# A change to a kernel

A Trainium2 kernel in Tile. Each change is traced through the code before it is run; then its result is given, and at the end why.

## The inputs

From the reference program:

~~~python
D_MODEL = 2048
BATCH = 1
SEQ = 128
DEPTH = 4
DEC_BATCH = 1
DEC_SEQ = 256
PAST_LEN = 128
GRID_W = 64
N_MIXERS = 3
HEAD_DIM = 128
EPS = 1e-6
NEG_INF = -1e30
ROPE_THETA = 10000.0
WIN_HEADS = D_MODEL // HEAD_DIM
WIN_KV_HEADS = WIN_HEADS // 4
WIN_WIDTH = WIN_HEADS * HEAD_DIM
WIN_KV_WIDTH = WIN_KV_HEADS * HEAD_DIM
WINDOW = 128
BLOCK = 128
NAT_HEADS = D_MODEL // HEAD_DIM
NAT_WIDTH = NAT_HEADS * HEAD_DIM
NAT_ROWS = 8
NAT_COLS = 16
NAT_QCOLS = 16
NAT_KCOLS = NAT_QCOLS + NAT_COLS
GMLP_WIDTH = 2 * D_MODEL
GMLP_GROUPS = 16
CHUNK = 128
kernel_name = 'hybrid_diffusion_prefix_step'
_drawn_inputs = setup_inputs
def setup_inputs(seed: int = 0) -> dict:
    key = jax.random.key(seed)
    ks = iter(jax.random.split(key, 32))
    nrm = lambda shape: jax.random.normal(next(ks), shape, jnp.float32)
    n_win, n_nat, n_gm = _n_of_kind(0), _n_of_kind(1), _n_of_kind(2)
    d = D_MODEL
    return {
        'x_prompt': nrm((BATCH, SEQ, d)),
        'x_sample': nrm((DEC_BATCH, DEC_SEQ, d)),
        'cache_win_k': nrm((DEC_BATCH, n_win, PAST_LEN, WIN_KV_HEADS, HEAD_DIM)),
        'cache_win_v': nrm((DEC_BATCH, n_win, PAST_LEN, WIN_KV_HEADS, HEAD_DIM)),
        'cache_nat_k': nrm((DEC_BATCH, n_nat, PAST_LEN, NAT_HEADS, HEAD_DIM)),
        'cache_nat_v': nrm((DEC_BATCH, n_nat, PAST_LEN, NAT_HEADS, HEAD_DIM)),
        'c': nrm((DEC_BATCH, d)),
        'c_ctx': nrm((d,)),
        'norm_g': 1.0 + 0.02 * nrm((DEPTH, d)),
        'w_ada': nrm((DEPTH, d, 3 * d)) * (0.2 * d ** -0.5),
        'b_ada': 0.02 * nrm((DEPTH, 3 * d)),
        'win_w_in': nrm((n_win, d, 2 * WIN_WIDTH + 2 * WIN_KV_WIDTH)) * d ** -0.5,
        'win_q_norm': 1.0 + 0.02 * nrm((n_win, HEAD_DIM)),
        'win_k_norm': 1.0 + 0.02 * nrm((n_win, HEAD_DIM)),
        'win_sink': nrm((n_win, WIN_HEADS)),
        'win_w_out': nrm((n_win, WIN_WIDTH, d)) * WIN_WIDTH ** -0.5,
        'nat_w_in': nrm((n_nat, d, 4 * NAT_WIDTH)) * d ** -0.5,
        'nat_q_norm': 1.0 + 0.02 * nrm((n_nat, HEAD_DIM)),
        'nat_k_norm': 1.0 + 0.02 * nrm((n_nat, HEAD_DIM)),
        'nat_rel_bias': 0.5 * nrm((n_nat, NAT_HEADS, 2 * NAT_ROWS - 1, 2 * NAT_COLS - 1)),
        'nat_w_out': nrm((n_nat, NAT_WIDTH, d)) * NAT_WIDTH ** -0.5,
        'gmlp_w_in': nrm((n_gm, d, 3 * GMLP_WIDTH)) * d ** -0.5,
        'gmlp_ln_g': 1.0 + 0.02 * nrm((n_gm, GMLP_WIDTH)),
        'gmlp_ln_b': 0.02 * nrm((n_gm, GMLP_WIDTH)),
        'gmlp_w_s': nrm((n_gm, GMLP_GROUPS, CHUNK, CHUNK)) * CHUNK ** -0.5,
        'gmlp_b_s': 1.0 + 0.02 * nrm((n_gm, GMLP_GROUPS, CHUNK)),
        'gmlp_w_out': nrm((n_gm, GMLP_WIDTH, d)) * GMLP_WIDTH ** -0.5,
    }
def setup_inputs(seed=0):
    import zlib
    import numpy as np
    out = dict(_drawn_inputs(seed))
    spreads = {}
    factors = {'cache_win_k': 8.0,
     'cache_win_v': 8.0,
     'cache_nat_k': 8.0,
     'cache_nat_v': 8.0,
     'norm_g': 2.816,
     'win_q_norm': 8.0,
     'win_k_norm': 2.699,
     'win_sink': 64.0,
     'win_w_out': 3.019,
     'nat_q_norm': 8.0,
     'nat_k_norm': 2.992,
     'nat_rel_bias': 8.0,
     'nat_w_out': 4.09,
     'gmlp_ln_g': 8.0,
     'gmlp_ln_b': 8.0,
     'gmlp_b_s': 8.0}
    for name, (base, spread) in spreads.items():
        noise = np.random.default_rng([zlib.crc32(name.encode()), seed]).standard_normal(out[name].shape)
        drawn = base * np.exp(spread * noise) if base else spread * noise
        out[name] = __import__('jax').numpy.asarray(drawn.astype(out[name].dtype))
    for name, factor in factors.items():
        out[name] = (out[name] * factor).astype(out[name].dtype)
    return out
~~~

## The kernel

This version passes the check below. Parts that the changes do not touch are left out, as marked.

~~~python
from itertools import chain
import concourse.bass as bass
import concourse.tile as tile
from concourse import mybir
from concourse.masks import make_identity
F32 = mybir.dt.float32
F32R = mybir.dt.float32r
BF16 = mybir.dt.bfloat16
AF = mybir.ActivationFunctionType
ALU = mybir.AluOpType
AX = mybir.AxisListType
P = 128
T = 384
D = 2048
EPS = 1e-6
NEG = -1e30
NR, NH, NL = 4, 3, 3
ADA_SLACK = 1.2
HEAD_GAP = (3, 4, 4, 3)
WO_AT = (5, 10)
MAIN_CP = (2, 3)
R_AT = (1, 3, 5, 6, 8, 9, 11, 12)
TAIL = 2
PE_ADA = {1: (4, 5, 6, 7), 2: (6, 7), 3: (6, 7)}
CUT = (4, 7, 10)
RD, PD = 5, 2
NPAIR, NXP = 9, 4
def _bcast(ap, axis, n):
    a = [list(x) for x in ap.ap]
    a.insert(axis, [0, n])
    return bass.AP(ap.tensor, ap.offset, a)
class _Eng:
    def __init__(self, rec, name):
        self._r, self._n = rec, name
    def __getattr__(self, op):
        def f(*a, **k):
            self._r.ops.append((self._n, op, a, k))
        return f
class Rec:
    def __init__(self, nc):
        self.real, self.ops = nc, []
        for e in ("tensor", "vector", "scalar", "gpsimd", "sync"):
            setattr(self, e, _Eng(self, e))
    def emit(self):
        for e, op, a, k in self.ops:
            getattr(getattr(self.real, e), op)(*a, **k)
class Net:
    def __init__(self, tc, pool, psum, dram, a):
        self.tc, self.nc, self.a = tc, Rec(tc.nc), a
        self.pe_t = self.dve_t = self.act_t = self.slot_t = 0.0
        self.lr = {}
        def t(name, cols, dt=F32):
            return pool.tile([P, cols], dt, name=name, tag=name)
        self.pool, self.seq = pool, 0
        self.hH, self.hL = t("hH", 16 * T, F32R), t("hL", 16 * T, F32R)
        self.pm, self.px = list(range(NPAIR)), []
        self.xt = [None] * NXP
        self.raw = [t(f"raw{i}", 1024) for i in range(NR)]
        self.H = [t(f"H{i}", 1024, F32R) for i in range(NH)]
        self.L = [t(f"L{i}", 1024, F32R) for i in range(NL)]
        self.araw = [None, None]
        self.cbc = t("cbc", 2048)
        self.qT = t("qT", 2 * T, F32R)
        self.aux = t("aux", 1536)
        self.junk = t("junk", 1024, BF16)
        self.ident = t("ident", P)
        self.identR = t("identR", P, F32R)
        self.ones = t("ones", P)
        self.mask = t("mask", 256, F32R)
        self.sel = t("sel", 4)
        self.spad = t("spad", 64)
        self.sT = t("sT", 32)
        self.normg = t("normg", 64)
        self.bada = t("bada", 192)
        self.sink = t("sink", 32)
        self.gk, self.gq = t("gk", P), t("gq", P)
        self.ada = [t(f"ada{i}", 96) for i in range(2)]
        self.accA = t("accA", 32)
        self.Av = [t(f"Av{i}", 32) for i in range(2)]
        self.st = [t(f"st{i}", 12) for i in range(6)]
        self.st_i = 0
        self.sm = [t(f"sm{i}", 24) for i in range(2)]
        self.cqs = [t(f"cq{i}", 12) for i in range(4)]
        self.c12 = t("c12", 12)
        self.bn = t("bn", 3 * 8 * 6)
        self.mv = t("mv", 6)
        self.bk = [psum.tile([P, 512], F32, name=f"bk{i}", tag=f"bk{i}") for i in range(8)]
        self.srow = dram.tile([2, D], F32, name="srow", tag="srow")
        self.xs = dram.tile([P, 16 * T], F32, name="xs", tag="xs")
        self.misc = []
        self.headq, self.heads, self.head_gap = [], [], 99
        self.heads_done = 0
        self.convq, self.conv_limit, self.conv_done, self.burst = [], 0, 0, 1
        self.ada_half, self.ada_wait, self.ada_hold = -1, 0, False
        self.units, self.uw, self.ua, self.ur, self.nd, self.pos = [], 0, 0, 0, 0, 0
        self.r_done = self.r_bank = None
    @staticmethod
    def _n(ap):
        n = 1
        for s in ap.shape[1:]:
            n *= s
        return n
    def dma(self, out, in_):
        self.nc.sync.dma_start(out, in_)
    def _v(self, cost):
        self.dve_t = max(self.dve_t, self.slot_t) + cost
    def mm(self, out, lhsT, rhs, start, stop, **kw):
        self.pe_t += max(self._n(rhs) * (4 if rhs.dtype == F32 else 1), 128) / 2400 + 0.003
        self.nc.tensor.matmul(out, lhsT, rhs, start=start, stop=stop, **kw)
    def mm3(self, out, aH, aL, bH, bL, start, stop):
        self.mm(out, aH, bH, start, False)
        self.mm(out, aH, bL, False, False)
        self.mm(out, aL, bH, False, stop)
    def trR(self, out, in_):
        self.pe_t += 0.057
        self.nc.tensor.transpose(out.bitcast(F32R), in_, self.identR)
    def vtt(self, out, in0, in1, op):
        self._v(self._n(out) / 960 + 0.07)
        self.nc.vector.tensor_tensor(out=out, in0=in0, in1=in1, op=op)
    def vts(self, out, in0, s1, s2, op0, op1=None):
        self._v(self._n(out) / 1920 + 0.13)
        if op1 is None:
            self.nc.vector.tensor_scalar(out=out, in0=in0, scalar1=s1, scalar2=None, op0=op0)
        else:
            self.nc.vector.tensor_scalar(out=out, in0=in0, scalar1=s1, scalar2=s2, op0=op0, op1=op1)
    def vstt(self, out, in0, s, in1, op0, op1):
        self._v(self._n(out) / 960 + 0.13)
        self.nc.vector.scalar_tensor_tensor(out=out, in0=in0, scalar=s, in1=in1, op0=op0, op1=op1)
    def vttr(self, out, in0, in1, op0, op1, scalar, acc):
        self._v(self._n(out) / 960 + 0.13)
        self.nc.vector.tensor_tensor_reduce(out=out, in0=in0, in1=in1, op0=op0, op1=op1, scale=1.0,
                                            scalar=scalar, accum_out=acc)
    def vcopy(self, out, in_):
        self._v(self._n(out) / 960 + 0.07)
        self.nc.vector.tensor_copy(out, in_)
    def vmax(self, out, in_):
        self._v(self._n(in_) / 960 + 0.07)
        self.nc.vector.tensor_reduce(out=out, in_=in_, op=ALU.max, axis=AX.X)
    def act(self, out, in_, f=AF.Copy, **kw):
        self.act_t = max(self.act_t, self.slot_t) + self._n(in_) / 1190 + (0.25 if kw else 0.1)
        self.nc.scalar.activation(out, in_, f, **kw)
    def ev(self, out, in_):
        if self.act_t <= self.dve_t:
            self.act(out, in_)
        else:
            self.vcopy(out, in_)
    def split(self, h, l, src):
        self.act(h, src)
        self.vtt(l, src, h.bitcast(F32), ALU.subtract)
    def pow(self, out, in_):
        n = self._n(out)
        self.nc.gpsimd.tensor_tensor(out=out, in0=in_, in1=self.c12[:, :n], op=ALU.pow)
    def new(self, tag, cols, dt=F32):
        self.seq += 1
        return self.pool.tile([P, cols], dt, name=f"{tag}_{self.seq}", tag=tag)
    def palloc(self, pref="m", dt=F32):
        for p in ((self.px, self.pm) if pref == "x" else (self.pm, self.px)):
            if p:
                i = p.pop(0)
                return i, self.new(f"pair{i}", 1536, dt)
        raise RuntimeError("no pair free")
    def prel(self, pr):
        i = pr[0]
        (self.pm if i < NPAIR else self.px).append(i)
    def scratch(self):
        a, b, c, d = (self.new(n, 896) for n in ("Pt", "PH", "PTH", "PLT"))
        self.S, self.rbc = d[:, :T], d[:, T:2 * T]
        self.sqs, self.diag = (b[:, :T], c[:, 512:896]), b[:, T:2 * T]
        self.htmp = [a[:, :T], a[:, T:2 * T], b[:, :T]]
        self.arow = c[:, :256]
    def xc(self, b):
        return self.xt[b // 4][:, b % 4 * T:(b % 4 + 1) * T]
    def stat(self):
        self.st_i = (self.st_i + 1) % len(self.st)
        return self.st[self.st_i]
    def gbank(self):
        self.g_i = (self.g_i + 1) % len(self.gl)
        if self.gl[self.g_i] == self.r_bank:
            self.g_i = (self.g_i + 1) % len(self.gl)
        return self.bk[self.gl[self.g_i]]
    def abank(self):
        self.a_i = (self.a_i + 1) % len(self.al)
        return self.bk[self.al[self.a_i]]
    def banks(self, g, a):
        self.gl, self.al, self.g_i, self.a_i = g, a, -1, -1
    def start_stream(self, units):
        self.units = units
        self.idx, cnt = [], {"w": 0, "a": 0}
        for k, _ in units:
            k = "a" if k == "a" else "w"
            self.idx.append(cnt[k])
            cnt[k] += 1
        self.at = {q: [i for i, (k, _) in enumerate(units) if k == q] for q in "war"}
        self.freed, self.a_used = [False] * cnt["w"], 0
        self.at_a, self.a_last = {}, {}
        self.prepped = 0
    def a_place(self, n):
        if n < 64:
            n = n % 12
            return (f"pair{n}", 1536) if n < 8 else (("araw0", "araw1", "ck", "cv")[n - 8], 1024)
        n %= 11
        return (f"pair{n}", 1536) if n < 9 else (("ck", "cv")[n - 9], 1024)
    def slot(self, i):
        return self.at_a[i][:, :1024] if self.units[i][0] == "a" else self.raw[self.idx[i] % NR]
    def dma_upto(self, n):
        while self.nd <= n and self.nd < len(self.units):
            k, m = self.units[self.nd][0], self.idx[self.nd]
            if k != "a" and m >= NR and not self.freed[m - NR]:
                break
            if k == "a":
                tag, cols = self.a_place(m)
                if self.a_last.get(tag, -1) >= self.a_used:
                    break
                self.a_last[tag] = m
                self.at_a[self.nd] = self.new(tag, cols)
            self.dma(self.slot(self.nd), self.units[self.nd][1])
            self.nd += 1
    def prep(self, upto):
        while self.prepped <= upto and self.prepped < len(self.at["w"]):
            j = self.at["w"][self.prepped]
            if self.nd <= j:
                self.dma_upto(j)
            if self.nd <= j:
                return
            w = self.prepped
            self.split(self.H[w % NH], self.L[w % NL], self.slot(j))
            self.lr[w] = self.dve_t
            self.freed[self.idx[j]] = True
            self.prepped += 1
    def ahead(self, w):
        ws = self.at["w"]
        self.dma_upto(ws[min(w + RD, len(ws) - 1)])
    def take(self, pd=PD):
        w = self.uw
        self.uw += 1
        self.pos = self.at["w"][w] + 1
        self.slot_t = self.pe_t
        self.ahead(w)
        self.prep(w + pd)
        assert self.prepped > w
        self.ahead(w)
        self.pe_t = max(self.pe_t, self.lr[w])
        return self.H[w % NH], self.L[w % NL]
    def take_raw(self, k):
        n = self.ua if k == "a" else self.ur
        i = self.at[k][n]
        self.ahead(self.prepped - 1)
        self.dma_upto(i)
        assert self.nd > i
        if k == "a":
            self.ua += 1
        else:
            self.ur += 1
        return i, self.slot(i)
    def raw_done(self, i):
        if self.units[i][0] == "a":
            self.a_used += 1
        else:
            self.freed[self.idx[i]] = True
    def bg(self):
        self.step_r()
        self.step_heads()
        if max(self.dve_t, self.act_t) < self.pe_t + 2:
            self.step_misc()
        self.step_conv()
        self.step_ada()
    def step_misc(self):
        for g in list(self.misc):
            try:
                next(g)
            except StopIteration:
                self.misc.remove(g)
    def spawn(self, g):
        try:
            next(g)
        except StopIteration:
            return
        self.misc.append(g)
    def step_heads(self):
        self.head_gap += 1
        for g in list(self.heads):
            try:
                next(g)
            except StopIteration:
                self.heads.remove(g)
                self.heads_done += 1
        if self.headq and self.head_gap >= HEAD_GAP[self.ada_layer] and self.headq[0][0]():
            g = self.headq.pop(0)[1]()
            next(g)
            self.heads.append(g)
            self.head_gap = 0
    def step_conv(self, burst=0):
        n, burst = 0, burst or self.burst
        while self.convq and n < burst and self.conv_done < self.conv_limit:
            ready, src = self.convq[0]
            if not ready():
                return
            self.convq.pop(0)
            c = self.conv_done % 16
            self.split(self.hH[:, c * T:(c + 1) * T], self.hL[:, c * T:(c + 1) * T], src())
            self.conv_done += 1
            n += 1
    def force(self, what, cond):
        n = 0
        while not cond():
            n += 1
            assert n < 400, what
            self.step_heads()
            self.step_misc()
            if what == "conv":
                self.step_conv(8)
    @staticmethod
    def dve_chunks(l):
        return 16 - 2 * len(PE_ADA[l]) - (2 * len(MAIN_CP) if l == 1 else 0)
    def ada_plan(self):
        self.aseq = []
        segs = [(0, 2)] + [(l, p) for l in (1, 2, 3) for p in range(3)]
        for s, (l, p) in enumerate(segs):
            if p == 2:
                nbs = [32 + c for c in range(16)]
            else:
                nbs = [part * 16 + c for c in range(8 * p, 8 * p + 8) for part in range(2) if c < self.dve_chunks(l)]
            for n, half in enumerate((0, 1) if s % 2 == 0 else (1, 0)):
                self.aseq += [(l, p, nb, i, half, n) for i, nb in enumerate(nbs)]
        self.ada_at = self.ada_dma = 0
    def ada_fetch(self):
        while self.ada_dma < min(self.ada_at + 2, len(self.aseq)):
            l, _, nb, _, half, _ = self.aseq[self.ada_dma]
            self.araw[self.ada_dma % 2] = self.new(f"araw{self.ada_dma % 2}", 1024)
            self.dma(self.araw[self.ada_dma % 2], self.a["w_adaT"][l, nb, half])
            self.ada_dma += 1
    def ada_one(self):
        l, p, nb, i, half, second = self.aseq[self.ada_at]
        if half != self.ada_half:
            self.ada_half = half
            for cond in range(2):
                self.dma(self.cbc[:, cond * 1024:(cond + 1) * 1024],
                         self.srow[cond:cond + 1, half * 1024:(half + 1) * 1024].to_broadcast([P, 1024]))
            self.ada_wait = 1
            return
        r = self.araw[self.ada_at % 2]
        for cond in range(2):
# ... lines 343 to 345 left out
            else:
                init, out = self.bada[:, l * 48 + nb:l * 48 + nb + 1], acc
            self.vttr(self.junk, r, self.cbc[:, cond * 1024:(cond + 1) * 1024], ALU.mult, ALU.add, init, out)
        self.ada_at += 1
    def step_ada(self):
        if self.ada_at >= len(self.aseq) or self.ada_hold:
            return
        self.ada_fetch()
        if self.ada_wait > 0:
            self.ada_wait -= 1
            return
        l, p = self.aseq[self.ada_at][:2]
        if l > self.ada_layer + 1 or (self.ada_layer == 0 and (l, p) == (1, 2)):
            return
        if self.dve_t + 2.4 <= self.pe_t + ADA_SLACK:
            self.ada_one()
    def ada_need(self, l, p):
        while self.ada_at < len(self.aseq) and self.aseq[self.ada_at][:2] <= (l, p):
            self.ada_fetch()
            self.ada_one()
    def mod(self, l, p, cond, c):
        col = cond * 48 + p * 16 + c
        return self.ada[l % 2][:, col:col + 1]
    def make_A(self, l, c0=0, n=16):
        ada = self.ada[l % 2].rearrange("p (c m) -> p c m", c=2)
        av = self.Av[l % 2].rearrange("p (c m) -> p c m", c=2)
        g = _bcast(self.normg[:, l * 16 + c0:l * 16 + c0 + n], 1, 2)
        self.vstt(av[:, :, c0:c0 + n], ada[:, :, 16 + c0:16 + c0 + n], 1.0, g, ALU.add, ALU.mult)
    def setup(self):
        nc, a = self.nc, self.a
        self.scratch()
        craw, th = self.arow[:, :32], self.arow[:, 32:64]
        self.dma(craw, a["cT"])
        for i in range(NXP):
            self.xt[i] = self.new(f"pair{NPAIR + i}", 1536)
            self.dma(self.xt[i], a["xT"][:, i * 1536:(i + 1) * 1536])
        self.dma_upto(10)
        nc.scalar.dma_start(self.sel, a["sel"])
        self.act(th, craw, AF.Tanh, scale=0.5)
        make_identity(nc.real, self.ident)
        nc.vector.memset(self.ones, 1.0)
        nc.vector.memset(self.c12, -0.5)
        self.vstt(th, th, 1.0, craw, ALU.add, ALU.mult)
        self.vts(self.sT, th, 0.5, None, ALU.mult)
        self.pad_s()
        nc.scalar.dma_start(self.normg, a["normg"])
        nc.scalar.dma_start(self.bada, a["bada"])
    def pad_s(self):
        self.nc.vector.memset(self.spad, 0.0)
        self.vcopy(self.spad.rearrange("p (k m) -> p k m", m=32)[:, :, 0:2],
                   self.sT[:, :4].rearrange("p (k m) -> p k m", m=2))
    def setup2(self, step):
        crow, rtmp = self.cbc, self.aux
        if step == 0:
            self.dma(crow[0:2, :], self.a["crow"])
            self.dma(self.sink, bass.AP(self.a["sink"].tensor, 0, [[0, P], [1, 32]]))
            self.act(self.identR, self.ident)
        elif step < 3:
            r = crow[0:2, (step - 1) * 1024:step * 1024]
            self.act(rtmp[0:2, :1024], r, AF.Tanh, scale=0.5)
            self.vstt(rtmp[0:2, :1024], rtmp[0:2, :1024], 1.0, r, ALU.add, ALU.mult)
            self.vts(r, rtmp[0:2, :1024], 0.5, None, ALU.mult)
        elif step == 3:
            self.dma(self.srow, crow[0:2, :])
    def ssq(self, b, last):
        if b == 0:
            self.act(self.S, self.xc(b), AF.Square)
        else:
            self.sq = self.sqs[b % 2]
            self.act(self.sq, self.xc(b), AF.Square)
            if not last:
                self.vtt(self.S, self.S, self.sq, ALU.add)
    def rstd1(self, bank):
        st, st2 = self.stat(), self.stat()
        for n, src in enumerate((self.S, self.sq)):
            for t in range(3):
                self.mm(bank[:, t:t + 1], src[:, t * P:(t + 1) * P], self.ones[:, 0:1], n + t == 0, n + t == 3,
                        skip_group_check=True)
        self.vts(st[:, :3], bank[:, :3], 1.0 / D, EPS, ALU.mult, ALU.add)
        self.pow(st2[:, :3], st[:, :3])
        self.rst = st2
    def rstd2(self, bank):
        for t in range(3):
            d = self.diag[:, t * P:(t + 1) * P]
            self.vts(d, self.ident, self.rst[:, t:t + 1], None, ALU.mult)
            self.mm(bank[:, t * P:(t + 1) * P], self.ones, d, t == 0, t == 2, skip_group_check=True)
        self.act(self.rbc, bank[:, :T])
        self.rbank = bank
    def h_step(self, l, c, p):
        if c is not None:
            tmp = self.htmp[c % 3]
            self.vtt(tmp, self.xc(c), self.rbc if c > 1 else self.rbank[:, :T], ALU.mult)
            av = self.Av[l % 2]
            parts = [(lo, hi, av[:, k * 16 + c:k * 16 + c + 1], self.mod(l, 0, k, c)) for k, lo, hi in ((0, 0, P), (1, P, T))]
            if c % 2 == 0:
                for lo, hi, s, b in parts:
                    self.vts(tmp[:, lo:hi], tmp[:, lo:hi], s, b, ALU.mult, ALU.add)
        if p is not None:
            h = self.hH[:, p * T:(p + 1) * T]
            self.act(h, self.htmp[p % 3])
        if c is not None and c % 2:
            for lo, hi, s, b in parts:
                self.act(tmp[:, lo:hi], tmp[:, lo:hi], AF.Identity, scale=s, bias=b)
        if p is not None:
            self.vtt(self.hL[:, p * T:(p + 1) * T], self.htmp[p % 3], h.bitcast(F32), ALU.subtract)
    def h_ahead(self, l, load=None):
        self.ada_hold = True
        def step(c):
            if c == 8 and self.dve_chunks(l) > 8:
                self.ada_need(l, 1)
                self.make_A(l, 8, self.dve_chunks(l) - 8)
            if c <= 16:
                self.h_step(l, c if c < 16 else None, c - 1 if c else None)
        for c in range(3):
            step(c)
        def pre(j):
            if j in (1, 3):
                self.outs(j // 2)
            if j == 3 and load:
                load()
            step(2 * j + 3)
            step(2 * j + 4)
            if j == 6:
                self.ada_hold = False
            if j == 7:
                self.px = list(range(NPAIR, NPAIR + NXP))
        return pre
    def a_unit(self, bank, H, L, c0, start, stop):
        for j in range(8):
            c = c0 + j
            hh, hl = self.hH[:, c * T:(c + 1) * T], self.hL[:, c * T:(c + 1) * T]
            w = slice(j * P, (j + 1) * P)
            self.mm(bank[:, :T], H[:, w], hh, start and j == 0, False)
            self.mm(bank[:, :T], H[:, w], hl, False, False)
            self.mm(bank[:, :T], L[:, w], hh, False, stop and j == 7)
    def b_unit(self, bk3, H, L, k):
        for j in range(2):
            c = 2 * k + j
            w = slice(j * 512, (j + 1) * 512)
            for t in range(3):
                o = c * T + t * P
                self.mm3(bk3[t], self.hH[:, o:o + P], self.hL[:, o:o + P], H[:, w], L[:, w], c == 0, c == 15)
    def a_blocks(self, n, last=False):
        banks = [self.gbank() for _ in range(n)]
        for p in range(2):
            for i in range(n):
                H, L = self.take()
                self.a_unit(banks[i], H, L, p * 8, p == 0, p == 1)
                if p == 0:
                    if last and i == n - 1:
                        self.conv_limit, self.burst = 8, 4
                    self.bg()
                else:
                    yield banks[i]
    def b_block(self, pre=None):
        bk3 = [self.gbank() for _ in range(3)]
        for k in range(8):
            H, L = self.take()
            if pre:
                pre(k)
            self.b_unit(bk3, H, L, k)
            if k < 7:
                self.bg()
        return bk3
    def x_load(self, l, b):
        i = NPAIR + b // 4
        if b % 4 == 0:
            self.force("xpair", lambda: i in self.px)
            self.px.remove(i)
            self.xt[b // 4] = self.new(f"pair{i}", 1536)
        src = self.a["xT"] if l == 0 else self.xs
        self.dma(self.xc(b), src[:, b * T:(b + 1) * T])
    def w_out(self, l, parts, pairs):
        last = l == 3
        lag = []
        def store(b):
            self.dma((self.a["y"] if last else self.xs)[:, b * T:(b + 1) * T], self.xc(b))
        def flush():
            for b in lag:
                if b < 15 or last:
                    store(b)
                if not last:
                    self.ssq(b, b == 15)
            lag.clear()
        banks = self.bk[4:6]
        def units(n0, n1):
            for n in range(n0, n1):
                c, u = divmod(n, 8)
                self.pe_ada_unit(banks[c], u, *self.take_raw("a"))
                if n == 7:
                    self.act(self.arow, banks[0][:, :256])
        for b in range(3):
            self.x_load(l, b)
        for p in range(parts):
            self.force("conv", lambda: self.conv_done >= 8 * p + 8)
            self.burst = 1
            if p == parts - 1:
                for i in pairs:
                    self.prel(i)
                assert len(self.pm) == NPAIR, self.pm
                self.scratch()
            for b in range(16):
                H, L = self.take()
                if p == 0 and b < 13:
                    self.x_load(l, b + 3)
                flush()
                bank = self.gbank()
                self.a_unit(bank, H, L, (p % 2) * 8, True, True)
                for cond, lo, hi in ((0, 0, P), (1, P, T)):
                    xs = self.xc(b)[:, lo:hi]
                    self.vstt(xs, bank[:, lo:hi], self.mod(l, 2, cond, b), xs, ALU.mult, ALU.add)
                if p == parts - 1:
                    lag.append(b)
                if p == parts - 1 and b >= 12:
                    self.ada_hold = True
                if b < 15 or p < parts - 1:
                    self.bg()
                if p == parts - 1 and not last:
                    if b == 14:
                        units(0, CUT[0])
                    for n, cp in enumerate(PE_ADA[l + 1][:-2]):
                        if b == WO_AT[n]:
                            self.pe_ada_mm(self.bk[5])
                        elif b == WO_AT[n] + 1:
                            self.pe_ada_out(l + 1, cp, self.bk[5])
            self.conv_limit = max(self.conv_limit, 8 * p + 24)
        flush()
        if not last:
# ... lines 574 to 579 left out
            def outs(c):
                self.pe_ada_out(l + 1, PE_ADA[l + 1][c - 2], banks[c])
                if c == 0:
                    self.act(self.arow, banks[1][:, :256])
            self.outs = outs
    def squares(self, pr, st, lo, hi):
        for i in range(lo, hi):
            self.act(self.junk[:, :P], pr[:, i * P:(i + 1) * P], AF.Square, accum_out=st[:, i:i + 1])
    def rope(self, X, C, S):
        ti = self.palloc("x")
        tmp = ti[1][:, :512]
        xv = X.rearrange("p (h a b f) -> p h a b f", h=4, a=2, b=2)
        tv = tmp.rearrange("p (h a b f) -> p h a b f", h=4, a=2, b=2)
        sv = S.rearrange("p (a b f) -> p a b f", a=2, b=2)
        for b in range(2):
            self.vtt(tv[:, :, :, b, :], xv[:, :, :, 1 - b, :], _bcast(sv[:, :, b, :], 1, 4), ALU.mult)
        x3 = X.rearrange("p (h d) -> p h d", h=4)
        self.vtt(x3, x3, _bcast(C, 1, 4), ALU.mult)
        self.vtt(X, X, tmp, ALU.add)
        self.prel(ti)
    def evac3(self, bk3, pr):
        for t in range(3):
            self.act(pr[:, t * 512:(t + 1) * 512], bk3[t])
    def k_gen(self, kind, li, grp, pi):
# ... lines 604 to 613 left out
        for t in range(3):
# ... lines 615 to 618 left out
            else:
                X = pr[:, t * 512:(t + 1) * 512]
# ... lines 621 to 631 left out
        hi, lo = self.palloc("x", F32R), self.palloc("x", F32R)
# ... lines 633 to 667 left out
        lo, hi, ri = self.palloc("m", F32R), self.palloc("m", F32R), self.palloc("x")
# ... lines 669 to 673 left out
        def gen():
            self.split(H[:, :512], L[:, :512], raw)
            grp["v"] = (hi, lo)
            yield
            dst = self.a["new_nat_v"] if kind == "nat" else self.a["new_win_v"][li]
            n = grp["n"] * 512 if kind == "nat" else 0
            self.dma(dst[:, n:n + 512], raw)
            self.prel(ri)
# ... lines 682 to 702 left out
        hi, lo = self.palloc("x", F32R), self.palloc("x" if grp["n"] < 3 else "m", F32R)
# ... lines 704 to 760 left out
        for t, lo, hi, src in seg:
# ... lines 762 to 774 left out
        for t, lo, hi, _ in seg:
# ... lines 776 to 792 left out
        bank = self.abank()
# ... lines 794 to 807 left out
    def bias_load(self, h):
        rb = self.a["relb"]
        bt = self.aux[:, (h % 2) * 768:(h % 2) * 768 + 768].rearrange("p (t k) -> p t k", t=2)
        for t in range(2):
            for r in range(2):
                rq = 2 * t + r
                self.dma(bt[64 * r:64 * r + 64, t, :256], rb[h, :, (7 - rq) * 64:(11 - rq) * 64])
    def z_blocks(self, h, n=1, last=False):
        for bank in self.a_blocks(n, last):
            if h % 4 == 0:
                self.zp.append(self.palloc())
            z = self.zz(h)
            self.act(z, bank[:, :T], AF.Tanh, scale=0.5)
            self.vstt(z, z, 1.0, bank[:, :T], ALU.add, ALU.mult)
            h += 1
            self.zdone = h
            self.bg()
    def zz(self, h):
        return self.zp[h // 4][1][:, (h % 4) * T:(h % 4 + 1) * T]
# ... lines 827 to 862 left out
    def tables(self, kind):
        t = self.tb[1]
        self.act(self.mask, t[:, 512:768])
        if kind == "win":
            for i in range(4):
                v = self.aux[:, i * 256:(i + 1) * 256].rearrange("p (t d) -> p t d", t=2)
                self.vtt(v, v, _bcast(t[:, i * P:(i + 1) * P], 1, 2), ALU.mult)
        self.prel(self.tb)
    def attn_layer(self, l, kind, li):
# ... lines 872 to 874 left out
        def kb(bk3, grp):
            pi = self.palloc("x")
            self.evac3(bk3, pi[1])
            self.spawn(self.k_gen(kind, li, grp, pi))
        def qb(bk3, grp):
            self.px.sort()
            pi = self.palloc("x")
            self.evac3(bk3, pi[1])
            self.spawn(self.q_gen(kind, li, grp, pi))
        def queue(grp, kvg):
            for i in range(4):
                h = grp["n"] * 4 + i
                def ready(h=h):
                    ok = "q" in grp and "k" in kvg and "v" in kvg and self.zdone >= h + (l == 3)
                    if ok and "cache" not in kvg:
                        if "asked" not in kvg and self.heads_done == h:
                            kvg["asked"] = True
                            self.spawn(self.cache_gen(kind, li if kind == "win" else h // 4, kvg))
                        return False
                    return ok
                self.headq.append((ready, lambda h=h: self.head(kind, li, h, grp, kvg, self.zz)))
        def load():
            self.tables_load(kind, li)
        grps = [{"n": g, "cq": self.cqs[g]} for g in range(4)]
# ... lines 899 to 955 left out
        def loads(nb):
            self.dma(lng, bass.AP(a["lng"].tensor, nb * 512, [[0, P], [1, 512]]))
            self.dma(lnb, bass.AP(a["lnb"].tensor, nb * 512, [[0, P], [1, 512]]))
        def loads2(nb):
            self.dma(wsb, a["wsT"][:, nb * 256:(nb + 1) * 256])
            self.dma(bsb, bass.AP(a["bs"].tensor, nb * 256, [[0, P], [1, 256]]))
# ... lines 962 to 978 left out
        def norm_gen(nb):
            pr = vp[nb][1]
            for t in range(3):
                v = pr[:, t * 512:(t + 1) * 512]
                self.vts(v, v, self.mv[:, 2 * t:2 * t + 1], st2[:, t:t + 1], ALU.subtract, ALU.mult)
                self.vtt(v, v, lng, ALU.mult)
                self.vtt(v, v, lnb, ALU.add)
                yield
            if nb < 7:
                loads(nb + 1)
# ... lines 989 to 1033 left out
    def pe_ada_unit(self, bank, u, i, r):
        pad = self.spad.rearrange("p (k m) -> p k m", k=2)
        for j in range(2):
            kc = 2 * u + j
            w = self.sT[:, 2 * kc:2 * kc + 2] if u else pad[:, j, :]
            for part in range(2):
                g = 2 * j + part
                self.pe_t -= 0.32
                self.mm(bank[32 * g:32 * g + (2 if u else 32), :256], w, r[:, j * 512 + part * 256:j * 512 + part * 256 + 256],
                        u == 0, u == 7, tile_position=(0, 32 * g))
        self.raw_done(i)
    def pe_ada_mm(self, bank, between=None):
        for u in range(8):
            self.pe_ada_unit(bank, u, *self.take_raw("a"))
            if between:
                between(u)
        self.act(self.arow, bank[:, :256])
    def pe_ada_out(self, l, cp, small):
        for k in range(2):
            self.mm(small[:, 256 + k * 4:260 + k * 4], self.arow[:, k * P:(k + 1) * P], self.sel, True, True)
        out = self.ada[l % 2].rearrange("p (c a k) -> p c a k", c=2, a=3)[:, :, 0:2, 2 * cp:2 * cp + 2]
        bb = self.bada[:, l * 48:l * 48 + 48].rearrange("p (a k) -> p a k", a=3)[:, 0:2, 2 * cp:2 * cp + 2]
        for cond in range(2):
            self.vtt(out[:, cond], small[:, 256:264].rearrange("p (k a c) -> p c a k", c=2, a=2)[:, cond], bb, ALU.add)
        self.make_A(l, 2 * cp, 2)
# ... lines 1059 to 1077 left out
    def startup(self):
        kb, vb, sb = self.bk[0:3], self.bk[3:6], self.bk[6:8]
# ... lines 1080 to 1083 left out
        def groups(cp):
            for bk3 in (kb, vb):
                H, L = self.take(0)
                for j in range(2):
                    c = 2 * cp + j
                    w = slice(j * 512, (j + 1) * 512)
                    for t in range(3):
                        o = c * T + t * P
                        self.mm3(bk3[t], self.hH[:, o:o + P], self.hL[:, o:o + P], H[:, w], L[:, w], c == 0, c == 15)
                        yield
        def gate(cp, banks):
            H, L = self.take(0)
# ... lines 1096 to 1108 left out
        def steps(it, n=16):
            for _ in range(n):
                next(it, None)
# ... lines 1112 to 1157 left out
    def gate_gen(self):
        for h in range(4):
            z, pi = self.zz(h), self.palloc("x")
            th = pi[1][:, :T]
            self.act(th, z, AF.Tanh, scale=0.5)
            self.vstt(z, th, 1.0, z, ALU.add, ALU.mult)
            self.prel(pi)
            self.zdone = h + 1
            yield
    def plan(self):
        a, u = self.a, []
        self.r_cps, late, ends = list(MAIN_CP), [], []
# ... lines 1170 to 1185 left out
        for l in range(4):
            if l in (0, 3):
                li = l // 3
                B = lambda nb: [a["win_B"][li, nb, k] for k in range(8)]
# ... lines 1190 to 1211 left out
            elif l == 1:
                B = lambda nb: [a["nat_B"][nb, k] for k in range(8)]
# ... lines 1214 to 1226 left out
        for end, t in reversed(list(zip(ends, late))):
# ... lines 1228 to 1245 left out
def _tileA(w):
    k, n = w.shape
    return w.reshape(k // 1024, 8, P, n // P, P).transpose(0, 3, 2, 1, 4).reshape(k // 1024, n // P, P, 1024)
def _tileB(w):
    k, n = w.shape
    return w.reshape(k // 256, 2, P, n // 512, 512).transpose(3, 0, 2, 1, 4).reshape(n // 512, k // 256, P, 1024)
def _arrays(inp):
# ... lines 1253 to 1284 left out
    C = np.stack([cos, cos], axis=2).reshape(2, P, P)
    S = np.stack([-sin, sin], axis=2).reshape(2, P, P)
# ... lines 1287 to 1317 left out
_OUTS = {"y": (P, 16 * T), "new_win_k": (2, P, 512), "new_win_v": (2, P, 512),
         "new_nat_k": (P, 2048), "new_nat_v": (P, 2048)}
def build(shapes):
    import concourse.bacc as bacc
    nc = bacc.Bacc("TRN2", target_bir_lowering=False, num_devices=1, dynamic_dma_scratch_size=1024)
    a = {}
    for n, s in shapes.items():
        a[n] = nc.dram_tensor("i_" + n, s, F32, kind="ExternalInput").ap()
    for n, s in _OUTS.items():
        a[n] = nc.dram_tensor("o_" + n, s, F32, kind="ExternalOutput").ap()
    with tile.TileContext(nc) as tc:
        with tc.tile_pool(name="sb", bufs=1) as pool, \
                tc.tile_pool(name="ps", bufs=1, space=bass.MemoryType.PSUM) as psum, \
                tc.tile_pool(name="dr", bufs=1, space=bass.MemoryType.DRAM) as dram, \
                tc.manual_schedule():
            net = Net(tc, pool, psum, dram, a)
            net.run()
            net.nc.emit()
    return nc, net
def kernel(**inputs):
    from concourse.bass_utils import run_bass_kernel_spmd
    arrays = _arrays(inputs)
    nc, _ = build({n: v.shape for n, v in arrays.items()})
    r = run_bass_kernel_spmd(nc, [{"i_" + n: v for n, v in arrays.items()}], core_ids=[0]).results[0]
    y = r["o_y"].reshape(P, 16, T).transpose(1, 0, 2).reshape(D, T).T
    return (y[None, :P].copy(), y[None, P:].copy(),
            r["o_new_win_k"].transpose(0, 1, 2).reshape(1, 2, P, 4, P),
            r["o_new_win_v"].reshape(1, 2, P, 4, P),
            r["o_new_nat_k"].reshape(1, 1, P, 16, P),
            r["o_new_nat_v"].reshape(1, 1, P, 16, P))
~~~

## The check

Each version is built for the chip and then run in the instruction-level simulator with its race detector on. The run must end, and the outputs must be finite and agree with the reference within bounds. A version can fail by a data race, a semaphore race, a deadlock, NaN or inf, wrong values, a read of memory that it has not written, or a refusal by the build. The simulator fills memory that was never written with NaN and refuses most reads of bytes that still belong to an earlier tile. Tile gives a tile its slot at its first write; tiles of one tag take their slots in the order in which the code first writes them, while other ready work may be reordered; a deadlock over slots is found when the kernel is built.

## Change 1, to the kernel above

~~~diff
--- before.py
+++ after.py
@@ -1,3 +1,5 @@
+import heapq
+import re
 from itertools import chain
 import concourse.bass as bass
 import concourse.tile as tile
@@ -33,16 +35,222 @@
     def __init__(self, rec, name):
         self._r, self._n = rec, name
     def __getattr__(self, op):
-        def f(*a, **k):
-            self._r.ops.append((self._n, op, a, k))
-        return f
+        return lambda *a, **k: self._r.add(self._n, op, a, k)
 class Rec:
+    GRAIN = 8
+    OUTS = ("out", "accum_out")
     def __init__(self, nc):
-        self.real, self.ops = nc, []
+        self.real, self.ops, self.bytes = nc, [], {}
         for e in ("tensor", "vector", "scalar", "gpsimd", "sync"):
             setattr(self, e, _Eng(self, e))
+        self.wr, self.rd, self.bank, self.main = {}, {}, {}, None
+    @staticmethod
+    def span(ap):
+        if not hasattr(ap, "tensor"):
+            ap = ap[:, :]
+        name = re.match(r"[A-Za-z]+\d*", ap.tensor.name).group()
+        p = [[int(v) for v in x] for x in ap.ap]
+        if name in ("i", "o"):
+            return None
+        if name in ("xs", "srow"):
+            return name, 0, 8
+        lo = int(ap.offset) % max(p[0][0], 1)
+        hi = lo + sum(s * (n - 1) for s, n in p[1:] if s > 0) + 1
+        return name, lo, hi
+    @staticmethod
+    def cols(ap):
+        n = 1
+        for s in ap.shape[1:]:
+            n *= s
+        return n
+    def cost(self, e, op, a, k):
+        n = self.cols(a[0] if a else k["out"])
+        if e == "tensor":
+            if op == "transpose":
+                d = 84 if a[0].dtype == F32R else 109
+            elif "tile_position" in k:
+                d = 128
+            elif a[2].dtype == F32R:
+                d = max((n + 32) / 2.4, 112)
+            else:
+                d = max(4 * (n + 16) / 2.4, 224)
+            return d, d + 190
+        if e == "vector":
+            if op == "tensor_tensor_reduce":
+                return n / 0.96 + 250, n / 0.96 + 330
+            if op in ("tensor_tensor", "tensor_copy", "bn_stats", "tensor_reduce"):
+                m = self.cols(k.get("in_", a[1] if len(a) > 1 else None)) if op == "tensor_reduce" else 512 if op == "bn_stats" else n
+                d = m / 0.96 + 72
+            elif op == "scalar_tensor_tensor":
+                d = n / 0.96 + (129 if hasattr(k["scalar"], "ap") else 70)
+            elif op == "tensor_scalar":
+                d = n / 1.92 + 190
+            else:
+                d = n / 0.96 + 90
+            return d, d + 90
+        if e == "scalar":
+            if op == "dma_start":
+                return 400, 2600
+            d = n / 1.2 + 97 + (75 if hasattr(k.get("scale"), "ap") or hasattr(k.get("bias"), "ap") else 0)
+            d += 95 if "accum_out" in k else 0
+            return d, d + 115
+        if e == "gpsimd":
+            return 650 + 140 * n, 750 + 140 * n
+        return 330, 2100
+    def dma_bytes(self, a):
+        n = 1
+        for s in a[0].shape:
+            n *= s
+        return n * 4
+    def add(self, e, op, a, k):
+        i = len(self.ops)
+        w = [k[x] for x in self.OUTS if x in k] + ([a[0]] if a else [])
+        r = [v for x, v in k.items() if x not in self.OUTS] + list(a[1:])
+        w = [self.span(x) for x in w]
+        r = [self.span(x) for x in r if hasattr(x, "ap") or hasattr(x, "tensor")]
+        data, order = set(), set()
+        G = self.GRAIN
+        for s in r:
+            if s:
+                for g in range(s[1] // G, (s[2] - 1) // G + 1):
+                    x = self.wr.get((s[0], g))
+                    if x is not None:
+                        data.add(x)
+        for s in w:
+            if s:
+                for g in range(s[1] // G, (s[2] - 1) // G + 1):
+                    x = self.wr.get((s[0], g))
+                    if x is not None:
+                        (order if self.ops[x][0] == e == "tensor" else data).add(x)
+                    for x in self.rd.get((s[0], g), ()):
+                        (order if self.ops[x][0] == e else data).add(x)
+                if s[0][:2] == "bk" and e == "tensor":
+                    x = self.bank.get(s[0])
+                    if x is not None:
+                        order.add(x)
+                    self.bank[s[0]] = i
+        if e == "tensor" and any(s and s[0] in ("hH", "hL") for s in r):
+            if self.main is not None:
+                order.add(self.main)
+            self.main = i
+        self.ops.append((e, op, a, k))
+        for s in r:
+            if s:
+                for g in range(s[1] // G, (s[2] - 1) // G + 1):
+                    self.rd.setdefault((s[0], g), []).append(i)
+        for s in w:
+            if s:
+                for g in range(s[1] // G, (s[2] - 1) // G + 1):
+                    self.wr[s[0], g] = i
+                    self.rd[s[0], g] = []
+        if not hasattr(self, "dep"):
+            self.dep, self.dur, self.lat, self.eng, self.load = [], [], [], [], []
+        order -= data
+        self.dep.append([(x, True) for x in data] + [(x, False) for x in order])
+        d, l = self.cost(e, op, a, k)
+        self.dur.append(d)
+        self.lat.append(l)
+        self.eng.append("tensor vector scalar gpsimd sync".split().index(e))
+        self.load.append(self.dma_bytes(a) / 395.0 if op == "dma_start" else 0)
+    SEM = 45
+    def ready_at(self, i, start, done):
+        t = 0.0
+        for x, data in self.dep[i]:
+            v = done[x] + (self.SEM if self.eng[x] != self.eng[i] else 35) if data else start[x] + 1
+            if v > t:
+                t = v
+        return t
+    def in_order(self):
+        n = len(self.ops)
+        free, dma = [0.0] * 5, 0.0
+        start, done = [0.0] * n, [0.0] * n
+        for i in range(n):
+            e = self.eng[i]
+            t = max(free[e], self.ready_at(i, start, done))
+            start[i] = t
+            free[e] = t + self.dur[i]
+            if self.load[i]:
+                dma = max(dma, t + 700) + self.load[i]
+                done[i] = max(dma + 1300, t + self.lat[i])
+            else:
+                done[i] = t + self.lat[i]
+        return start, done
+    def due(self, start):
+        n = len(self.ops)
+        late = [1e12] * n
+        for i in range(n - 1, -1, -1):
+            if self.eng[i] == 0:
+                late[i] = start[i]
+            for x, data in self.dep[i]:
+                v = late[i] - (self.lat[x] + self.load[x] + self.SEM if data else 0)
+                if v < late[x]:
+                    late[x] = v
+        return late
+    MARGIN = 250
+    def schedule(self, late):
+        n = len(self.ops)
+        succ, left = [[] for _ in range(n)], [0] * n
+        for i in range(n):
+            left[i] = len(self.dep[i])
+            for x, _ in self.dep[i]:
+                succ[x].append(i)
+        start, done = [0.0] * n, [0.0] * n
+        free, dma = [0.0] * 5, 0.0
+        wait, ready = [[] for _ in range(5)], [[] for _ in range(5)]
+        key = [float(i) if self.eng[i] == 0 else late[i] for i in range(n)]
+        for i in range(n):
+            if not left[i]:
+                heapq.heappush(wait[self.eng[i]], (0.0, i))
+        count = 0
+        while count < n:
+            best, be = None, None
+            for e in range(5):
+                if ready[e]:
+                    t = free[e]
+                elif wait[e]:
+                    t = max(free[e], wait[e][0][0])
+                else:
+                    continue
+                if best is None or t < best:
+                    best, be = t, e
+            e, t = be, best
+            while wait[e] and wait[e][0][0] <= t:
+                i = heapq.heappop(wait[e])[1]
+                heapq.heappush(ready[e], (key[i], i))
+            i = ready[e][0][1]
+            if e in (1, 2) and wait[e]:
+                end, hold = t + self.dur[i], None
+                for est, j in wait[e]:
+                    if est < end and late[j] < end and late[j] < late[i] and (hold is None or est < hold):
+                        hold = est
+                if hold is not None:
+                    free[e] = hold
+                    continue
+            heapq.heappop(ready[e])
+            start[i] = t
+            free[e] = t + self.dur[i]
+            if self.load[i]:
+                dma = max(dma, t + 700) + self.load[i]
+                done[i] = max(dma + 1300, t + self.lat[i])
+            else:
+                done[i] = t + self.lat[i]
+            count += 1
+            for s in succ[i]:
+                left[s] -= 1
+                if not left[s]:
+                    r = self.ready_at(s, start, done)
+                    if self.eng[s] == 0 and any(self.eng[x] and d for x, d in self.dep[s]):
+                        r += self.MARGIN
+                    heapq.heappush(wait[self.eng[s]], (r, s))
+        return start, done
+    def order(self, passes=3):
+        start, done = self.in_order()
+        for _ in range(passes):
+            start, done = self.schedule(self.due(start))
+        return sorted(range(len(self.ops)), key=lambda i: (start[i], i))
     def emit(self):
-        for e, op, a, k in self.ops:
+        for i in self.order():
+            e, op, a, k = self.ops[i]
             getattr(getattr(self.real, e), op)(*a, **k)
 class Net:
     def __init__(self, tc, pool, psum, dram, a):
~~~

### Trace

1. Hunks in order.
 - Imports: `heapq`, `re`.
 - `_Eng.__getattr__`: each call goes to `Rec.add` instead of a plain append.
 - `Rec.__init__`: new dictionaries `wr`, `rd`, `bank` and the marker `main`.
 - `span`, `cols`, `cost`, `dma_bytes`: describe an operand as (name, lo, hi) in columns, and estimate durations.
 - `add`: records edges between operations per 8-column grain.
 - `ready_at`, `in_order`, `due`, `schedule`, `order`: a list scheduler over five engines.
 - `emit`: emits in scheduled order rather than recorded order. All pool tags, all eight banks, `xs` and `srow` are affected through order alone. No new tile, shape or instruction appears.

2. Is the new order a legal topological order of the recorded edges? A data edge gives `done[x] + 45` or `+ 35`; an order edge gives `start[x] + 1`. A successor enters `wait` only after `left[s]` reaches 0, and its start is at least that value. So every predecessor has a strictly smaller start, and `sorted(..., key=lambda i: (start[i], i))` keeps it earlier. The `hold` branch sets `free[e]` to an `est` greater than t, so the loop advances. This closes: only missing edges can do harm.

3. PSUM accumulation. Could a `start=True` matmul move among another group's matmuls in the same bank? For PE writes, `x = self.bank.get(s[0])` adds an edge to the previous PE write of that bank and `self.bank[s[0]] = i` advances the chain. Each bank's PE writes therefore keep recorded order, whatever columns they use. The Trainium skill says `first_mm` clears the whole bank's bits on the touched quadrants, and that reset keeps its place. Overlapping reads by ScalarE or VectorE get data edges both ways. Reads at disjoint columns are left to Tile, which serializes same-bank pairs of two engines.

4. DRAM. `xs` and `srow` return `(name, 0, 8)`, so each access conflicts with every other except read with read. Inputs and outputs have names beginning `i_` and `o_`; the regex stops at the underscore and returns None. Inputs are never written, and each printed output store has its own place. Missing edges there are harmless.

5. Grain bookkeeping. With two tiles' first trip: a write to columns 0:384 of `hH` sets `wr["hH",0..47]` and clears `rd` there. A later reader finds `wr`; a later writer finds `wr` and all readers since. A partially written grain keeps its older writer as a predecessor of the newer one, so the order is transitive. `lo = offset % p[0][0]` gives the column, and `hi` adds positive strides times count minus one. `accum_out` is in `OUTS`; scalar, bias and scale operands fall under the reads. `make_identity(nc.real, self.ident)` still goes to the real object before `emit`. Within a fixed tile, values are kept.

6. Rotating tiles. `new` names a tile `f"{tag}_{self.seq}"`, and the regex reduces `pair9_57` to `pair9`, so tenants of one tag share a name. Accesses to the same columns in successive tenants do get edges. What of different columns? Nothing in `add` marks a change of tenant: the edge loop runs only over `range(s[1] // G, (s[2] - 1) // G + 1)`. Two tenants with disjoint column accesses get no edge.

7. Does that matter to Tile? The pool has `bufs=1`, so each tag has one slot. A new tenant takes it at its first write, and the old one gives it up only after all its accessors. Under recorded order, the old tenant's accesses all came first. If emission puts the new tenant's first write before an old tenant's last read, the write needs a slot whose release needs an instruction behind it. That is a cycle over slots, whatever columns are involved, if that instruction depends on the write or on work held behind it, for instance later on the same engine.

8. Concrete case, `pair` under adaLN units. `a_place` for n >= 64 gives `(f"pair{n}", 1536)` or 1024 wide, and `slot` writes only `[:, :1024]`. A pair used as `zp` holds four heads: `zz(h)` is columns (h % 4)*384, that is 0:384, 384:768, 768:1152, 1152:1536. A new tenant's DMA of columns 0:1024 gets write-after-read edges to readers of the first three heads. Columns 1152:1536 begin past 1024; grains are 0..127 against 144..191. A reader of the fourth head has no edge to that DMA. Its source is an input, which has span None, so no other edge comes from the source side.

9. A second case, `x_load`. It makes a new `pair9..pair12` tile and issues four DMAs of 384 columns, for instance `self.dma(self.xc(b), src[:, b * T:(b + 1) * T])`. At layer 0 the source is `xT`, again None. The first DMA gets edges only to users of columns 0:384 of the former tenant, the second only to 384:768. In recorded order `force("xpair", ...)` held them until the pair was released. That was a host-side condition and leaves no edge. `evac3`'s writes at 0:512, 512:1024 and 1024:1536 show that former tenants use all 1536 columns.

10. Would the scheduler really hoist? For sync, `ready` holds any operation whose predecessors are done, and it is issued at `max(free[e], est)`; nothing delays it to its due time, since `hold` applies only to `e in (1, 2)`. Issue costs 330 ns. `late` only ranks ready operations. Thus with an idle sync queue, an `x_load` of columns 0:384 starts as soon as that part of the old tile is done, while operations on the other columns are still waiting. Recorded order kept `nd` and `freed` limits in Python, and those are gone from the graph except as overlaps. Early starts are therefore the expected behaviour of this scheduler, over many rotations.

11. Could the scheduler luckily keep every rotation? `RD = 5` gave many DMAs to the sync queue, and a backlog could delay a few. Yet the number of rotations is large: x tiles in four layers, adaLN units, K, V and Q pairs, and rope temporaries using only 0:512. The exact lifetimes in `head`, `k_gen`, `q_gen` and `mix_gen` are left out, so no single overtaking pair can be timed from the print.

12. Fixed tiles such as `raw`, `H`, `L`, `aux`, `cbc` and `qT` have one tenant each for the whole kernel, so no slot changes hands there. Their orders rest on overlap alone, which is sufficient.

13. Weighing: values inside a tile, PSUM groups and DRAM stay ordered, so wrong values and races are less likely. The open hole is the change of tenant at disjoint columns, with an eager sync queue to exploit it. The build would meet it first, as a slot deadlock. The forecast is D, with some doubt because the lifetimes left out could keep the order by timing.

Verdict before the run: it deadlocks (chance of passing: 23 in 100).

### Result

The version deadlocked.

~~~text
DeadlockException: Deadlock detected!
Tile pair11_79_205 (needed by I-2073, InstActivation from kernel.py::254) is waiting for a slot of tag 'pair11' of pool 'sb' (bufs=1); all of that tag's slots are held by pair11_99_225.
If the tiles on a line above must be live at the same time, raise bufs= for their tag or give some of them another tag.
  line 1548, in kernel: nc, _ = build({n: v.shape for n, v in arrays.items()})
  line 1536, in build: with tile.TileContext(nc) as tc:
~~~

## Trying a fix

Steps 6 and 7 found it: `pair11_79_205`, needed by Activation I-2073, waits because the later tenant `pair11_99_225` was emitted first and holds the only slot. A repair can place every recorded access of one tenant before any access of the next, whatever the columns.

~~~diff
--- before.py
+++ after.py
@@ -45,4 +45,5 @@
             setattr(self, e, _Eng(self, e))
         self.wr, self.rd, self.bank, self.main = {}, {}, {}, None
+        self.tenant = {}
     @staticmethod
     def span(ap):
@@ -54,8 +55,8 @@
             return None
         if name in ("xs", "srow"):
-            return name, 0, 8
+            return name, 0, 8, name
         lo = int(ap.offset) % max(p[0][0], 1)
         hi = lo + sum(s * (n - 1) for s, n in p[1:] if s > 0) + 1
-        return name, lo, hi
+        return name, lo, hi, re.match(r"[A-Za-z]+\d*(_\d+)?", ap.tensor.name).group()
     @staticmethod
     def cols(ap):
@@ -110,4 +111,14 @@
         r = [self.span(x) for x in r if hasattr(x, "ap") or hasattr(x, "tensor")]
         data, order = set(), set()
+        for s in r + w:
+            if s:
+                t = self.tenant.get(s[0])
+                if t is None or t[0] != s[3]:
+                    for x in (t[1] if t else ()):
+                        (order if self.ops[x][0] == e else data).add(x)
+                    self.tenant[s[0]] = t = [s[3], []]
+                elif t[1][0] != i:
+                    order.add(t[1][0])
+                t[1].append(i)
         G = self.GRAIN
         for s in r:
~~~

The first recorded access of a tenant now follows every access of the former tenant, and the later ones follow that first access, so a tag changes hands in recorded order. The edges all point backwards in the record and cannot form a cycle. The risk left is a fault that the deadlock hid, such as an operand that `add` does not see, or a race that only the new order exposes. The printed dependencies look complete otherwise, so a pass is likelier. Chance of passing: 80 in 100.

The patched version passed the check.

The run confirms that orderly changes of tenant let the version build and pass in the simulator; the patched version was not run on a chip. The patch cures the fault and keeps the scheduler. Between a tag's successive tenants it forbids the overlap that the single slot does not allow, and it also keeps them in recorded order. It also puts later accesses of fixed tiles behind their first one, which no slot requires. The run does not show which recorded accesses were inverted.

## Why change 1 failed

With `bufs=1`, one tenant of a tag must be finished before the next is first written, whatever columns they use. The rule comes from Tile's slots: a tile takes its slot at its first write and gives it up after its last access. Before the change, `emit` replayed the recorded order, which kept the tenants apart; between the tenants of a tag, `add` kept only the overlaps of columns.

On a chip. The build stops while the instructions are being ordered, so no program exists and nothing reaches a chip.

The trace in hindsight. The forecast was right. Steps 6 and 7 decided it. The result settles the doubt in step 11: at least one rotation of a pair was inverted.

Step 7 describes a new tenant's write waiting behind an old tenant's last read. In the message the older tenant is the one without a slot, so the inversion went further than that.

Steps 8 and 9 offered DMA cases. Step 9's range of x pairs includes the tag of the message, but the waiting instruction is an activation, and whether an `x_load` wrote the tile that held the slot is not shown. The pass of the patched version does not test step 12 by itself, because the patch adds edges for fixed tiles too.

To carry over. When a change reorders recorded instructions over single-slot tags, check that its graph orders every access of one tenant before the next tenant's first write, including accesses to columns the two do not share.
